# A change to a kernel

A Trainium2 kernel in raw Bass. Each change is traced through the code before it is run; then its result is given, and at the end why.

## The inputs

From the reference program:

~~~python
D_MODEL = 2048
BATCH = 1
SEQ = 512
DEPTH = 2
N_EVEN = (DEPTH + 1) // 2
N_ODD = DEPTH // 2
RMS_EPS = 1e-6
DA_HEADS = 8
DA_QK_DIM = 64
DA_V_DIM = 2 * DA_QK_DIM
DA_WIDTH = DA_HEADS * DA_V_DIM
DA_QK_WIDTH = DA_HEADS * 2 * DA_QK_DIM
DA_QBLOCK = 128
GD_HEADS = 8
GD_DK = 128
GD_DV = 128
GD_WIDTH = GD_HEADS * GD_DV
GD_QKV = 2 * GD_HEADS * GD_DK + GD_WIDTH
GD_CONV = 4
GD_CHUNK = 64
EVEN_MIX = DA_WIDTH + GD_WIDTH
EV_A_END = 2 * DA_QK_WIDTH + 2 * DA_WIDTH
EV_SPLITS = (DA_QK_WIDTH, 2 * DA_QK_WIDTH, 2 * DA_QK_WIDTH + DA_WIDTH, EV_A_END, EV_A_END + GD_QKV, EV_A_END + GD_QKV + GD_WIDTH, EV_A_END + GD_QKV + GD_WIDTH + GD_HEADS)
EVEN_IN = EV_A_END + GD_QKV + GD_WIDTH + 2 * GD_HEADS
SW_HEADS = 32
SW_KV_HEADS = 4
SW_GROUP = SW_HEADS // SW_KV_HEADS
SW_HEAD_DIM = 64
SW_WIDTH = SW_HEADS * SW_HEAD_DIM
SW_KV_WIDTH = SW_KV_HEADS * SW_HEAD_DIM
SW_WINDOW = 128
ODD_SPLITS = (SW_WIDTH, SW_WIDTH + SW_KV_WIDTH, SW_WIDTH + 2 * SW_KV_WIDTH)
def setup_inputs(seed: int = 0) -> dict:
    key = jax.random.key(seed)
    ks = jax.random.split(key, 21)
    f32 = jnp.float32
    d = D_MODEL
    def nrm(k, shape, s):
        return jax.random.normal(k, shape, f32) * s
    dt = jnp.exp(jax.random.uniform(ks[14], (N_EVEN, GD_HEADS), f32, math.log(1e-3), math.log(1e-1)))
    return {
        'x': nrm(ks[0], (BATCH, SEQ, d), 1.0),
        'c': nrm(ks[1], (BATCH, d), 1.0),
        'norm_w': 1.0 + nrm(ks[2], (DEPTH, d), 0.02),
        'ada_w': nrm(ks[3], (DEPTH, d, 3 * d), 0.5 * d ** -0.5),
        'ada_b': nrm(ks[4], (DEPTH, 3 * d), 0.02),
        'ev_w_in': nrm(ks[5], (N_EVEN, d, EVEN_IN), d ** -0.5),
        'ev_w_out': nrm(ks[6], (N_EVEN, EVEN_MIX, d), EVEN_MIX ** -0.5),
        'ev_lam_q1': nrm(ks[7], (N_EVEN, DA_QK_DIM), 0.1),
        'ev_lam_k1': nrm(ks[8], (N_EVEN, DA_QK_DIM), 0.1),
        'ev_lam_q2': nrm(ks[9], (N_EVEN, DA_QK_DIM), 0.1),
        'ev_lam_k2': nrm(ks[10], (N_EVEN, DA_QK_DIM), 0.1),
        'ev_diff_norm': 1.0 + nrm(ks[11], (N_EVEN, DA_V_DIM), 0.02),
        'ev_conv_w': nrm(ks[12], (N_EVEN, GD_CONV, GD_QKV), GD_CONV ** -0.5),
        'ev_A_log': jnp.log(jax.random.uniform(ks[13], (N_EVEN, GD_HEADS), f32, 1.0, 16.0)),
        'ev_dt_bias': dt + jnp.log(-jnp.expm1(-dt)),
        'ev_delta_norm': 1.0 + nrm(ks[15], (N_EVEN, GD_DV), 0.02),
        'od_w_in': nrm(ks[16], (N_ODD, d, ODD_IN), d ** -0.5),
        'od_w_out': nrm(ks[17], (N_ODD, SW_WIDTH, d), SW_WIDTH ** -0.5),
        'od_sinks': nrm(ks[18], (N_ODD, SW_HEADS), 0.5),
        'final_norm_w': 1.0 + nrm(ks[19], (d,), 0.02),
    }
def setup_inputs(seed=0):
    import zlib
    import numpy as np
    out = dict(_drawn_inputs(seed))
    spreads = {}
    factors = {'norm_w': 8.0,
     'ada_b': 3.316,
     'ev_lam_q1': 64.0,
     'ev_lam_k1': 64.0,
     'ev_lam_q2': 8.0,
     'ev_lam_k2': 8.0,
     'ev_diff_norm': 8.0,
     'ev_A_log': 3.03,
     'ev_delta_norm': 8.0,
     'od_sinks': 64.0,
     'final_norm_w': 8.382}
    for name, (base, spread) in spreads.items():
        noise = np.random.default_rng([zlib.crc32(name.encode()), seed]).standard_normal(out[name].shape)
        drawn = base * np.exp(spread * noise) if base else spread * noise
        out[name] = jnp.asarray(drawn.astype(out[name].dtype))
    for name, factor in factors.items():
        out[name] = (out[name] * factor).astype(out[name].dtype)
    return out
~~~

## The kernel

This version passes the check below. Parts that the changes do not touch are left out, as marked.

~~~python
from contextlib import ExitStack
import numpy as np
import concourse.bass as bass
from concourse import mybir
F32 = mybir.dt.float32
F32R = mybir.dt.float32r
ALU = mybir.AluOpType
ACT = mybir.ActivationFunctionType
AX = mybir.AxisListType.X
P = 128
D = 2048
T = 512
KC = D // P
# ... lines 14 to 18 left out
NH0 = 8
NC0 = 8
SEC0 = [5, 4, 6, 7, 0, 1, 2, 3]
N_EARLY = 6
# ... lines 23 to 28 left out
SPARE = {(0, 0): 1}
DIRECT = (2, 6, 10, 14)
ADDED = [k for k in range(KC) if k not in DIRECT]
STREAM0 = [(h, c) for h in range(NH0) for c in range(NC0) if not (c == 3 and h < N_EARLY)]
AT0 = {hc: n for n, hc in enumerate(STREAM0)}
NG1 = 4
GH = 8
SLOTS = 8
# ... lines 37 to 77 left out
def build(nc, t, debug=None):
    ctx = ExitStack()
    with ctx:
        def sb(name, shape, dt=F32, where=ctx):
            return where.enter_context(nc.sbuf_tensor(name, shape, dt))
        def sem(name):
            return ctx.enter_context(nc.semaphore(name))
        mov_hi = sb("mov_hi", [P, KC * T], F32R)
        mov_lo = sb("mov_lo", [P, KC * T], F32R)
        res = sb("res", [P, KC * T])
# ... lines 88 to 91 left out
        ones = sb("ones", [P, P])[:]
        ADA_W = 512
        ada_t = sb("ada_t", [P, 4 * ADA_W])
        ada_acc = sb("ada_acc", [P, ADA_W])
        params = sb("params", [P, PARAM_W])
        cols, conv_w, ada_b, dtb, alog, sink = [params[:, a:a + w] for a, w in PARAM_AT.values()]
        mod = sb("mod", [P, 96])
        modA = sb("modA", [P, 32])
        silu_c = sb("silu_c", [P, KC])
# ... lines 101 to 208 left out
        SA0, SA1, TR, OA, GO, GW = bank[2:8]
# ... lines 210 to 216 left out
        tanh_c = sem("tanh_c")
# ... lines 218 to 225 left out
        hn_ok = sem("hn_ok")
# ... lines 227 to 236 left out
        ada_col = sem("ada_col")
# ... lines 238 to 245 stand in the diff
        proj = sem("proj")
# ... lines 247 to 253 left out
        gates_ok = sem("gates_ok")
# ... lines 255 to 315 left out
        dy_ok = sem("dy_ok")
# ... lines 317 to 334 left out
        t1_ok = sem("t1_ok")
# ... lines 336 to 351 left out
        def wait(eng, s, v):
            if v > 0:
                eng.wait_ge(s, v)
# ... lines 355 to 360 left out
                self.eng.wait_ge(self.sem, self.n)
# ... lines 362 to 368 stand in the diff
        EW = 2 * NB_E * P
# ... lines 370 to 382 left out
        Q = [slice(32 * q, 32 * q + 32) for q in range(4)]
# ... lines 384 to 399 left out
        C_NORM, C_FIN, C_DIFF, C_DELTA = 16, 48, 64, 65
        LATE = [k for k in range(KC) if k % NH0 < NH0 - 1] + [KC - 1, NH0 - 1]
        DA_S, DA_B, DA_C, DA_T = (0, 0, 0, 13), (0, 5, 8, 13), (4, 7, 12, 15), (8, 8, 13, 18)
# ... lines 403 to 409 stand in the diff
        SCAN = ((None, 59, 61), (63, 65, 67), (68, 70, 72), (73, 75, 77))
# ... lines 411 to 414 left out
        L1_T = [[(16 * w + 17, 16 * w + 20) for w in range(4)] for g in range(NG1)]
        L1_V = [[16 * w + 25 for w in range(3)] + [73] for g in range(NG1)]
        L1_T[-1][3], L1_V[-1][3] = (66, 67), 69
        KV_SPLIT = {4: 3}
# ... lines 419 to 425 stand in the diff
            return {s: left.get(s, []) + own.get(s, []) for s in {*left, *own}}
# ... lines 427 to 432 left out
        IN_BASE = 16 * len(SPARE)
# ... lines 434 to 441 left out
        def _(sp):
            sp.dma_start(params[:], t["params"]).then_inc(in_par, 16)
            for q in range(4):
                sp.dma_start(res[:, q * 4 * T:(q + 1) * 4 * T], t["x_t"][q]).then_inc(in_x[q], 16)
            def load_w(it, m, n0):
                if it * m + n0 < 2:
                    sp.wait_ge(wle_ok, 7 + n0)
                wait(sp, w_lo_ok, it * (4 * m) + 4 * (n0 - 1))
                sp.dma_start(w_raw[w_ring(n0)][:], w_pack[bass.ds(it * m + n0, 1), :, :].rearrange("a p c -> (a p) c"))\
                    .then_inc(in_w[w_ring(n0)], 16)
            def first_ada(n, q):
                (e, h), before = PIECES[n], LAST_PIECE.get(PIECES[n][0] - 1, -1)
                if e > 0 and q in UNITS[before]:
                    sp.wait_ge(ada_p_used, P_USED[before] + UNITS[before].index(q) + 1)
# ... lines 456 to 459 left out
            def early_w(e):
                wait(sp, wle_ok, e - 1)
# ... lines 462 to 481 left out
            load_w(0, 0, 1)
# ... lines 483 to 495 stand in the diff
                        sp.wait_ge(g_spilled, 16)
# ... lines 497 to 501 left out
            def out_loads(i, n0, nxt, xr_, base):
                for c in range(2):
                    wait(sp, res_ok, i * 2 + (base + c - 1))
                    n = 2 * i + c
                    sp.dma_start(xr_[c][:, 0:T], x_spill[n] if base else t["x_t"][n // 4, :, n % 4 * T:n % 4 * T + T])\
# ... lines 507 to 523 stand in the diff
            for i in range(6):
# ... lines 525 to 538 left out
            def group_loads(g):
                for c in range(1, 9):
                    if c == 2:
                        wait(sp, s1_ok, g * GH)
                        for r in range(2):
# ... lines 544 to 550 stand in the diff
            sp.wait_ge(spilled, 16 * 16)
            load_w(0, 2, N_OUT1 + 1)
            load_w(0, 2, N_OUT1 + 2)
            sp.wait_ge(y1_ok, 4 * NG1)
# ... lines 555 to 569 left out
        def _(pe):
# ... lines 571 to 594 left out
            def ada_products(n, q):
                if q == UNITS[n][0]:
                    wait(pe, ada_col_out, n)
                pe.wait_ge(*in_piece(n, q))
                for j in range(4):
                    kk = 4 * q + j
# ... lines 601 to 609 left out
            def early(e, part):
                kk, k = part // 2, 2 * e + part // 2
# ... lines 612 to 625 left out
            for i, k in enumerate(DIRECT):
                pe.wait_ge(sq_ok, k + 1)
                mm(OA, ones, hh[i % 2][:], start=(i == 0), stop=False).then_inc(ss_d, 1)
# ... lines 629 to 632 left out
            mm(OA, ones, sqx[:], start=False, stop=True).then_inc(ss_k, 1)
# ... lines 634 to 734 left out
            def inverse_u(h, l):
                settle()
                pe.wait_ge(w_ok[l], h + 1)
                blocks(SA0, lambda q, i, c: Y[Q[q], c], lambda q, i, c: XX[Q[q], 1, c]).then_inc(u_ok[l], 1)
            def last_y(h):
                settle()
                pe.wait_ge(xlast_ok, h + 1)
                for i in range(TT):
                    for q in (0, 2):
                        c = slice(32 * i, 32 * i + 32)
                        ins = mm(SA0[Q[q + 1], c], MT[Q[q], i, 32:64], XX[Q[q], 0, c], start=True, stop=True,
                                 tile_position=(32 * q, 32 * q + 32))
                ins.then_inc(y_ok, 1)
            def last_z(h):
                settle()
                pe.wait_ge(yev_ok, h + 1)
                for i in range(TT):
                    c = slice(32 * i, 32 * i + 32)
                    for q in (0, 2):
                        mm(SA1[Q[q], P + 32 * i:P + 32 * i + 32], Y[Q[q + 1], c], XX[Q[q + 1], 1, c], start=True, stop=True,
                           tile_position=(32 * q + 32, 32 * q))
# ... lines 756 to 780 left out
            def solve(h, c):
                if c == 0:
                    settle()
                    wait(pe, gy_ok, h)
# ... lines 785 to 804 left out
            def scores(h, b):
                if b == 0:
                    pe.wait_ge(aqk_ok, h * 2 + 2)
                    pe.wait_ge(off_ok[3], h + 1)
                elif b == 2 and h < NH0 - 1:
                    pe.wait_ge(vtok_ok, h + 1)
                    if h == 0:
                        pe.wait_ge(gates_ok, 2)
                    wait(pe, dy_ok, h)
                elif b > 1 or h == NH0 - 1:
                    pe.wait_ge(da_t, h * 8 + 2 * b)
                    if h < NH0 - 1:
                        pe.wait_ge(ATev_ok, h * 4 + 2)
                E, a = P * (b + 1), DA_S_AT[b] if h < NH0 - 1 else 0
                for m, dst in enumerate(DA_BANKS[b] if h < NH0 - 1 else (SA0, SA1)):
                    mm(dst[:, a:a + E], aq[R[m], b * P:b * P + P], ak[R[m], 0:E], start=True, stop=True).then_inc(sc_ok, 1)
            def turn(h, b):
# ... lines 822 to 828 left out
                    ins = nc.tensor.transpose((SA0 if b < 2 and h < NH0 - 1 else TR)[:, j:j + P], plane(h, b)[0][0][:, j:j + P], ident)
# ... lines 830 to 855 stand in the diff
                        if slot is not None and slot // (8 * SLOTS) == first // (8 * SLOTS):
                            st.setdefault(slot - first, []).append(lambda c=c, product=product: product(h, c))
            def tail_stages(h):
                st = {}
                scan_stages(h, st, 8 * SLOTS)
                for b in range(TT):
                    last = h == NH0 - 1
# ... lines 863 to 870 stand in the diff
                st = {24: [g_rows] if h == 0 else [],
                      22: [lambda: k_tokens(h)], 26: [lambda: kk_products(h)],
# ... lines 873 to 880 stand in the diff
                        st.setdefault(slot, []).append(lambda l=l, product=product: product(h, l))
                st.setdefault(INV[3][0], []).append(lambda: last_y(h))
                st.setdefault(INV[3][1], []).append(lambda: last_z(h))
                return st
            def head(h, before=None):
# ... lines 886 to 890 left out
                    st.update({8: [gates_turn], 18: [gates_sums]})
# ... lines 892 to 898 stand in the diff
                    p = proj_part(h, s)
                    if p is not None:
                        n = AT0[h, 0] + p // SLOTS
# ... lines 902 to 914 left out
                              first=KC, order=LATE)
# ... lines 916 to 923 stand in the diff
                for c in range(2):
                    if first:
                        proj_slot(n0 + c, 2, i, SLOTS - 1, first=KC, order=LATE)
# ... lines 927 to 934 stand in the diff
            out_chunks(0, N_OUT0, 0, True, False, osq)
# ... lines 936 to 970 left out
            def scores1(g, w):
# ... lines 972 to 975 left out
                wait(pe, t1_ok, 16 * g + 4 * w)
                wait(pe, ev1_ok, g * GH + 2 * w)
                for n in range(4):
                    for half_ in range(2):
                        q0, k0 = n * P + 64 * half_, n % 2 * 256 + 64 * half_
                        for r in range(2):
                            ins = mm(SC1[n // 2][r][R[half_], k0:k0 + 192], q1[R[r], w * T + q0:w * T + q0 + 64],
                                     kcur[R[r], q0:q0 + 192], start=True, stop=True, tile_position=(64 * r, 64 * half_))
                    if n % 2 == 1:
                        ins.then_inc(s1_ok, 1)
# ... lines 986 to 993 stand in the diff
                    ins = nc.tensor.transpose((TR, OA)[u % 2][:, n * P:n * P + P], pr[u % 2][:, n * P:n * P + P], ident)
                ins.then_inc(tr1_ok, 1)
            def values1(g, w):
# ... lines 997 to 1007 left out
                for n in range(1, 4):
                    for half_, out in enumerate((GO, TR)):
                        q0 = n * P + 64 * half_
                        for r in range(2):
# ... lines 1012 to 1020 stand in the diff
                    st.setdefault(L1_T[g][w][0], []).append(lambda w=w: turn1(g, 2 * w))
# ... lines 1022 to 1028 stand in the diff
                for s in range(8 * SLOTS):
                    for f in st.get(s, []):
# ... lines 1031 to 1095 left out
        def _(act):
            f = nc.scalar.activation
            step = Chain(act, a_step)
            def split_hi(n0, m, it, q):
                r = w_ring(n0)
                if q == 0:
# ... lines 1102 to 1104 left out
                    wait(act, proj, it * m + (n0 - 1))
# ... lines 1106 to 1108 left out
            f(silu_c[:], cols[:, 0:KC], ACT.Tanh, scale=0.5).then_inc(tanh_c, 1)
            nc.scalar.preload_act_table_set("natural_log_exp_and_others")
            for k in range(KC):
                if k in DIRECT:
                    buf = hh[DIRECT.index(k) % 2]
                    wait(act, ss_d, DIRECT.index(k) - 1)
                else:
                    buf = added_buf(ADDED.index(k))
                    wait(act, sqx_ok, ADDED.index(k) - 3)
                if k % 4 == 0:
                    act.wait_ge(in_x[k // 4], 16)
                f(buf[:], res[:, k * T:k * T + T], ACT.Square).then_inc(sq_ok, 1)
# ... lines 1121 to 1123 left out
            def affine(k, A, B, buf):
                act.wait_ge(hn_ok, k + 1)
# ... lines 1126 to 1128 left out
            rstd(rstd0[:], OA, 1.0 / D).then_inc(rstd_ok, 1)
            def early_hi(e):
                act.wait_ge(in_w[e % 2], 16 * (e // 2 + 1))
                wait(act, proj_e, e - 1)
# ... lines 1133 to 1145 left out
            f(ba_f[:], PJ[0], ACT.Copy).then_inc(ba_sb, 1)
            act.wait_ge(lo_ok, KC)
# ... lines 1148 to 1153 stand in the diff
                step(f(g_tmp[1][:], g_tmp[1][:], ACT.Exp))
                f(g_tmp[1][:], g_tmp[1][:], ACT.Ln, bias=1.0).then_inc(gsteps_a, 1)
            def gates_b():
# ... lines 1157 to 1159 left out
                f(egl[:].rearrange("p t h -> p (t h)"), OA[:, 96:128], ACT.Exp).then_inc(gsteps_a, 1)
# ... lines 1161 to 1166 left out
            def conv_tanh(h, i):
# ... lines 1168 to 1170 left out
                f((tmpK, tmpQ, tmpK)[i][:], (kbuf[h % 2], cq, cv)[i][:], ACT.Tanh, scale=0.5).then_inc(tanh_ok, 1)
            def q_square(h):
                act.wait_ge(silu_ok, silu_n(h, "q"))
                wait(act, osum_ok, h)
# ... lines 1175 to 1182 left out
            def z_tanh(h, c):
# ... lines 1184 to 1186 left out
                f(tmpK[:], PJ[w_ring(n0)], ACT.Tanh, scale=0.5).then_inc(tanh_ok, 1)
            def aqk_out(h, i):
                n0 = AT0[h, 4 + i]
                act.wait_ge(proj, n0 + 1)
                f((aq, ak)[i][:], PJ[w_ring(n0)], ACT.Copy, scale=(0.125, 1.0)[i]).then_inc(aqk_ok, 1)
# ... lines 1192 to 1208 left out
            def y_copy(h):
                act.wait_ge(y_ok, h * 3 + 3)
                f(Y[Q[1], :], SA0[Q[1], 0:P], ACT.Copy)
                f(Y[Q[3], :], SA0[Q[3], 0:P], ACT.Copy).then_inc(yev_ok, 1)
# ... lines 1213 to 1215 left out
            def new_values(h, c):
                act.wait_ge(U_ok, h * 4 + c + 1)
                f(vnew[:], GW[:, 2 * P:3 * P], ACT.Copy, scale=khalf[:, c:c + 1]).then_inc(vn_ok, 1)
# ... lines 1219 to 1225 left out
            def exps(h, b):
                E = plane_cols(h, b)
                pb, s_ = plane(h, b)
                for m in range(2):
                    act.wait_ge(da_m, h * 8 + (2 * b + m + 1))
                    f(pb[m][:, E], pb[m][:, E], ACT.Exp, scale=-1.0, bias=s_[:, m:m + 1],
                      accum_out=s_[:, 2 + m:3 + m]).then_inc(da_p, 1)
# ... lines 1233 to 1242 left out
            def att_square(h):
                act.wait_ge(pv_ok, h + 1)
                f(pa[1][:], OA, ACT.Square).then_inc(dsq_ok, 1)
# ... lines 1246 to 1250 left out
            def norm_rstd(h):
                act.wait_ge(slo_ok, h * 2 + 2)
                for n, (buf, out, bias, ready) in enumerate(((tA, SA0, OEPS, grn_ok), (pa[1], SA1, LEPS, drn_ok))):
                    act.wait_ge(sums_ok, h * 2 + n + 1)
                    step(f(buf[:], out, ACT.Ln, scale=1.0 / P, bias=small[:, bias:bias + 1]))
                    f(buf[:], buf[:], ACT.Exp, scale=-0.5).then_inc(ready, 1)
            def tail_stages(h):
                st = {}
                for b in range(TT):
                    last = h == NH0 - 1
# ... lines 1261 to 1358 left out
            for k in range(KC):
                act.wait_ge(hn_ok, KC + k + 1)
                f(mov_hi[:, k * T:k * T + T], (h1 + osq)[k % 4][:], ACT.Identity, bias=mod[:, 48 + k:48 + k + 1]).then_inc(hi_ok, 1)
# ... lines 1362 to 1372 left out
            def z1_tanh(g, w):
# ... lines 1374 to 1377 left out
                f(u1[:], PJ[w_ring(n0)], ACT.Tanh, scale=0.5).then_inc(th1_ok, 1)
            def q1_copy(g, w):
                n0 = N_L1 + 2 * w
                act.wait_ge(proj, g * 8 + (n0 + 1))
                f(q1[:, w * T:w * T + T], PJ[w_ring(n0)], ACT.Copy, scale=0.125).then_inc(q1_ok, 1)
            def exps1(g, u):
                act.wait_ge(m1_ok, g * GH + u + 1)
                for n in range(4):
                    f(pr[u % 2][:, n * P:n * P + P], pr[u % 2][:, n * P:n * P + P], ACT.Exp,
                      scale=-1.0, bias=st1[u % 2][:, n:n + 1], accum_out=st1[u % 2][:, 4 + n:5 + n])
# ... lines 1388 to 1412 left out
            def split_y1(ks):
                for k in ks:
                    act.wait_ge(y1_ok, k + 1)
                    f(mov_hi[:, k * T:k * T + T], res[:, k * T:k * T + T], ACT.Copy).then_inc(hi_ok, 1)
# ... lines 1417 to 1423 left out
            def final_scale(i, c):
                n = 2 * i + c
                if n < N_POOL:
                    act.wait_ge(osq_ok, KC + n + 1)
                    f(res[:, n * T:n * T + T], res[:, n * T:n * T + T], ACT.Copy,
                      scale=cols[:, C_FIN + n:C_FIN + n + 1]).then_inc(fsc_ok, 1)
# ... lines 1430 to 1435 left out
            for p, (t0, t1) in enumerate(PARTS):
                for c in range(2):
# ... lines 1438 to 1441 left out
                    f(osq2[c][:, t0:t1], res[:, k * T + t0:k * T + t1], ACT.Square).then_inc(sq_part, 1)
                act.wait_ge(oss_ok, p + 2)
                step(f(rs2[0][:, t0:t1], (TR, OA)[p][:, t0:t1], ACT.Ln, scale=1.0 / D, bias=EPS))
                f(GO[:, t0:t1], rs2[0][:, t0:t1], ACT.Exp, scale=-0.5).then_inc(frs_ok[0], 1)
                f(rs2[1][:, t0:t1], rs2[0][:, t0:t1], ACT.Exp, scale=-0.5).then_inc(frs_ok[1], 1)
        @block.vector
        def _(dve):
# ... lines 1449 to 1459 left out
            dve.wait_ge(tanh_c, 1)
# ... lines 1461 to 1484 stand in the diff
                V.tensor_tensor((hh + sq)[k % 4][:], res[:, k * T:k * T + T], rstd0[:], ALU.mult).then_inc(hn_ok, 1)
# ... lines 1486 to 1489 left out
            def norm1(k):
                if k >= 4:
                    dve.wait_ge(lo_ok, 2 * KC + k - 3)
                V.scalar_tensor_tensor(out=(h1 + osq)[k % 4][:], in0=res[:, k * T:k * T + T], scalar=modA[:, KC + k:KC + k + 1],
                                       in1=rstd1[:], op0=ALU.mult, op1=ALU.mult).then_inc(hn_ok, 1)
            def split_lo1(k):
                dve.wait_ge(hi_ok, 2 * KC + k + 1)
                V.scalar_tensor_tensor(out=mov_lo[:, k * T:k * T + T], in0=(h1 + osq)[k % 4][:], scalar=mod[:, 48 + k:48 + k + 1],
                                       in1=mov_hi[:, k * T:k * T + T].bitcast(F32), op0=ALU.add, op1=ALU.subtract).then_inc(lo_ok, 1)
            ada_acc_of = lambda e: (ada_acc, ada_row)[e % 2][:]
            def early_ada(n, q):
                e, acc = PIECES[n][0], ada_acc_of(PIECES[n][0])[:, piece_cols(n)]
                if q == 0:
                    dve.wait_ge(silu_c_ok, 1)
                    wait(dve, ada_col, LAST_PIECE.get(e - 2, -1) + 1)
# ... lines 1505 to 1517 left out
            for m, k in enumerate(ADDED):
                if m > 0:
                    dve.wait_ge(sq_ok, k + 1)
                    wait(dve, sqx_ok, m - 1)
                    V.tensor_tensor(sqx[:], sqx[:], added_buf(m)[:], ALU.add).then_inc(sqx_ok, 1)
            def lam_sums():
# ... lines 1524 to 1526 left out
                V.tensor_reduce(small[:, 8:10], lamp[:].rearrange("p (a c) -> p a c", a=2), AX, ALU.add).then_inc(gsteps, 1)
# ... lines 1528 to 1549 left out
            for n, (e, h) in enumerate(PIECES):
# ... lines 1551 to 1557 left out
                if UNITS[n][0] == 0:
                    wait(dve, ada_col, LAST_PIECE.get(e - 2, -1) + 1)
                    V.tensor_copy(acc, GW[:, piece_cols(n)]).then_inc(ada_row_ok, 1)
                else:
                    dve.wait_ge(ade_used, D_USED[n + 1])
                    V.tensor_tensor(acc, GW[:, piece_cols(n)], acc, ALU.add).then_inc(ada_row_ok, 1)
# ... lines 1564 to 1567 left out
                V.scalar_tensor_tensor(out=modA[:, k2], in0=mod[:, KC + ks[0]:KC + ks[-1] + 1], scalar=1.0,
                                       in1=cols[:, C_NORM + ks[0]:C_NORM + ks[-1] + 1],
                                       op0=ALU.add, op1=ALU.mult).then_inc(modA_ok, 1)
# ... lines 1571 to 1725 left out
            def inverse_level(h, l):
# ... lines 1727 to 1744 left out
                else:
# ... lines 1746 to 1748 left out
                    V.tensor_scalar(tile4(X64[:])[Q[1], :, 0:32], tile4(SA1[Q[1], 0:P]), -1.0, None, ALU.mult).then_inc(xfin_ok, 1)
# ... lines 1750 to 1752 left out
            def right_side(h, c):
                dve.wait_ge(ws_ok, h * 3 + c)
                r = rhs[:, c * P:c * P + P]
                V.scalar_tensor_tensor(out=r, in0=GW[:, 0:P], scalar=c_kg[:, c, h:h + 1], in1=r,
                                       op0=ALU.mult, op1=ALU.add).then_inc(rhs_ok, 1)
            def new_state(h, c):
# ... lines 1759 to 1762 left out
                V.scalar_tensor_tensor(out=S[:], in0=S[:], scalar=egl[:, c, h:h + 1],
                                       in1=GW[:, P:2 * P], op0=ALU.mult, op1=ALU.add).then_inc(S_ok, 1)
# ... lines 1765 to 1782 left out
            def combine(h, b):
# ... lines 1784 to 1789 left out
                V.scalar_tensor_tensor(out=pb[0][:, E], in0=pb[1][:, E], scalar=s_[:, 7:8], in1=pb[0][:, E],
                                       op0=ALU.mult, op1=ALU.add).then_inc(da_a, 1)
# ... lines 1792 to 1797 left out
            def tail_stages(h):
                st = {}
                scan_stages(h, st, 8 * SLOTS)
# ... lines 1801 to 1808 stand in the diff
                st.setdefault(LAST_VALUES if last else 19, []).insert(0, lambda: sums_in(h))
                st.setdefault(LAST_VALUES + 1 if last else 21, []).append(lambda: sums_lo(h))
                st.setdefault(29, []).append(lambda: gated(h, OA, pa[1], WSUB, 0, drn_ok, dy_ok))
# ... lines 1812 to 1831 left out
            def head(h, before=None):
# ... lines 1833 to 1836 left out
                else:
                    for slot, stage in ((9, gates_a), (12, gates_b), (19, gates_c), (21, gates_d)):
                        st[slot] = [stage] + st.get(slot, [])
# ... lines 1840 to 1847 stand in the diff
                        split_y(1)
                    p = proj_part(h, s)
                    if p is not None and p % 2 == 1:
                        split_lo(AT0[h, 0] + p // SLOTS + 1, 0, 0, p % SLOTS // 2)
# ... lines 1852 to 1858 stand in the diff
                    split_y(5)
            head(0)
# ... lines 1861 to 1874 stand in the diff
                if s in LAST_W:
                    split_lo(N_OUT0 + 1, 0, 0, LAST_W.index(s))
            split_y(KC - 2)
            split_y(KC - 1)
            def add_square(n, base, osq_):
                seen = (KC - 2) * (base // KC)
                dve.wait_ge(osq_ok, base + n + 1)
# ... lines 1882 to 1884 left out
                V.tensor_tensor(acc[:], acc[:], osq_[n % 2][:], ALU.add).then_inc(acc_ok, 1)
            def out_chunks(i, n0, base, xr_, xbase, gate, osq_, last_n=False, after=None, split=False):
                for c in range(2):
                    for q in range(4):
                        if not (last_n and c == 1) and not (split and c == 0):
                            split_lo(n0 + c + 1, 2, i, q)
# ... lines 1891 to 1901 stand in the diff
                                           scalar=mod[:, bass.ds(i * 2 + (gate + c), 1)], in1=xr_[c][:, 0:T],
                                           op0=ALU.mult, op1=ALU.add).then_inc(res_ok, 1)
                    if after is not None:
                        after(i, c)
            out_chunks(0, N_OUT0, 0, xr, 0, 32, osq, split=True)
# ... lines 1907 to 1923 stand in the diff
                if k >= 1:
# ... lines 1925 to 1938 left out
            def z1_silu(g, c):
                dve.wait_ge(th1_ok, g * 4 + c + 1)
                V.scalar_tensor_tensor(out=res[:, bass.ds(g * (4 * T) + c * T, T)], in0=u1[:], scalar=1.0,
                                       in1=PJ[w_ring(N_L1 + 2 * c + 1)], op0=ALU.add, op1=ALU.mult).then_inc(z1_ok, 1)
            blk = lambda ap: ap.rearrange("p (n c) -> p n c", n=4)
            def biased1(g, w, hf):
                dve.wait_ge(s1_ok, 8 * g + 2 * w + hf + 1)
                for r in range(2):
                    if g + w + hf > 0:
                        dve.wait_ge(mn1_ok, 16 * g + 4 * w + 2 * hf - 1 + r)
                    V.scalar_tensor_tensor(out=both[r][:], in0=dist1[:, hf * 512:hf * 512 + 512],
                                           scalar=con("slope1")[:, g * GH + 2 * w + r:g * GH + 2 * w + r + 1],
                                           in1=SC1[hf][r], op0=ALU.mult, op1=ALU.subtract).then_inc(t1_ok, 1)
                if hf == 0:
                    wait(dve, tr1_ok, GH * g + 2 * w)
                for r in range(2):
                    dve.wait_ge(t1_ok, 16 * g + 4 * w + 2 * hf + r + 1)
# ... lines 1956 to 1992 left out
            def group_stages(g):
                st = {14: [lambda: v_group(g)]}
                for w in range(4):
# ... lines 1996 to 1998 left out
                    st.setdefault(16 * w + 9, []).append(lambda w=w: biased1(g, w, 0))
                    st.setdefault(16 * w + 10, []).append(lambda w=w: biased1(g, w, 1))
                    st.setdefault(16 * w + 11, []).append(lambda w=w: maxima1(g, w, 0))
# ... lines 2002 to 2008 stand in the diff
                for s in range(8 * SLOTS):
# ... lines 2010 to 2016 left out
                    if g == NG1 - 1 and s == 8 * SLOTS - 1:
# ... lines 2018 to 2025 stand in the diff
                    dve.wait_ge(hi_ok, 3 * KC + k + 1)
                    V.tensor_tensor(mov_lo[:, k * T:k * T + T], res[:, k * T:k * T + T],
# ... lines 2028 to 2033 left out
            normalize1(NG1 - 1, 7)
            split_y1(range(6, 8))
# ... lines 2036 to 2042 stand in the diff
            split_y1(range(12, 14))
            split_lo(N_OUT1 + 1, 0, 0, 3)
# ... lines 2045 to 2051 stand in the diff
            for q in range(4):
                split_lo(N_OUT1 + KC - 1, 0, 0, q)
            add_square(KC - 3, KC, osq2)
            for p, (t0, t1) in enumerate(PARTS):
                for c in range(2):
                    k = KC - 2 + c
                    dve.wait_ge(part_ok, 2 * p + c + 1)
                    dve.wait_ge(in_xr[c], 16 * 16 + IN_BASE)
                    V.scalar_tensor_tensor(out=res[:, k * T + t0:k * T + t1], in0=PJ[w_ring(N_OUT1 + k)][:, t0:t1],
                                           scalar=mod[:, 80 + k:80 + k + 1], in1=xr2[c][:, t0:t1],
                                           op0=ALU.mult, op1=ALU.add).then_inc(res_part, 1)
# ... lines 2063 to 2081 left out
    return np.ascontiguousarray(np.concatenate(parts, axis=1)), np.ascontiguousarray(np.concatenate(lam, axis=1))
def turned_tokens(x):
    return np.ascontiguousarray(np.asarray(x, np.float32)[0].T.reshape(4, 4, P, T).transpose(0, 2, 1, 3)).reshape(4, P, 4 * T)
def packed_weights(w_in0, w_out0, w_in1, w_out1):
# ... lines 2086 to 2091 left out
    for n, (w, at) in enumerate(cols):
        out[n] = w[:, at:at + P].reshape(KC, P, P).transpose(1, 0, 2)
    first = np.empty((8, P, 2, NB_E, P), np.float32)
    for b, at in enumerate([8208 - P] + [SEC0[3] * 1024 + h * P for h in range(N_EARLY)]):
        first[:, :, :, b, :] = w_in0[:, at:at + P].reshape(8, 2, P, P).transpose(0, 2, 1, 3)
# ... lines 2097 to 2103 stand in the diff
    return first.reshape(32, P, 2048), np.ascontiguousarray(late).reshape(16 * 8, P, 1024)
def turned_back(out):
    halves = [out[:, KC * a:KC * b].reshape(P, KC, b - a).transpose(2, 1, 0).reshape(b - a, D) for a, b in ((0, 256), (256, 512))]
    return np.ascontiguousarray(np.concatenate(halves, axis=0))[None]
def kernel(**inputs):
    import concourse.bacc as _bacc
    from concourse.bass_utils import run_bass_kernel_spmd as _run
    nc = _bacc.Bacc("TRN2", target_bir_lowering=False, num_devices=1)
    arrays = {"x_t": turned_tokens(inputs["x"])}
# ... lines 2113 to 2118 stand in the diff
    build(nc, t)
    r = _run(nc, [{f"in_{name}": a for name, a in arrays.items()}], core_ids=[0])
    return turned_back(r.results[0]["out_0"])
~~~

## The check

Each version is built for the chip and then run in the instruction-level simulator with its race detector on. The run must end, and the outputs must be finite and agree with the reference within bounds. A version can fail by a data race, a semaphore race, a deadlock, NaN or inf, wrong values, a read of memory that it has not written, or a refusal by the build. The simulator fills memory that was never written with NaN and refuses most reads of bytes that still belong to an earlier tile. The race detector takes semaphore waits and drains, with what follows from them, as order. Queue order serves between TensorE's matmuls and transposes, except in the row-tile case below; on another engine it does not order a compute instruction's write after an earlier compute instruction's read, whatever the distance. It also counts as data races, when nothing orders them, two engines on one PSUM bank and 32-partition quadrant, reads included; two matmuls from different row tiles of one tiling mode into one bank and quadrant; and two Pool instructions in which different Q7 cores both read or both write the same 16 partitions, the cores being counted from each operand's start partition. A wait on an engine's compute instruction covers its earlier compute instructions. Most reads of SBUF or PSUM bytes last written under another tensor's name are refused, padding included.

## Change 1, to the kernel above

~~~diff
--- before.py
+++ after.py
@@ -238,8 +238,7 @@
         ada_col_out = sem("ada_col_out")
         in_ada = [sem(f"in_ada{i}") for i in range(2)]
         ada_used = sem("ada_used")
-        ada_sum = sem("ada_sum")
-        ada_out = sem("ada_out")
+        in_row = sem("in_row")
         in_w = [sem(f"in_w{i}") for i in range(2)]
         w_hi_ok = sem("w_hi_ok")
         w_lo_ok = sem("w_lo_ok")
@@ -362,7 +361,14 @@
         QEPS = P * EPS ** 0.5
         N_POOL = 5
         ADA_AT = [32 + 4 * b for b in (0, 1, 2, 3, 8, 9, 10, 11, 4, 5, 6, 7, 12, 13, 14, 15)]
-        B_OUT0, B_L1 = NH0, NH0 + 4
+        N_LATE, LATE_FROM, LATE_SLOTS = 128, 6, 5 * 8 * SLOTS - 14
+        late_slot = [LATE_FROM + p * LATE_SLOTS // N_LATE for p in range(N_LATE)]
+        def block_slot(n):
+            if n < 0:
+                return -1
+            h, c = STREAM0[n]
+            return h * NC0 * SLOTS + (SLOTS * c if h >= N_EARLY or c < 3 else 24 + 10 * (c - 4))
+        c_row, c_tanh = res[:, 4 * T:8 * T], res[:, 0:4 * T]
         OUT_D, OUT_P = [(5, 7), (7, 9), (9, 11), (11, 13), (13, 16)], [(0, 1), (1, 2), (2, 3), (3, 4), (4, 5)]
         N_OUT0 = len(STREAM0)
         N_KV, N_L1, N_OUT1 = N_OUT0 + KC, N_OUT0 + KC + 4, N_OUT0 + KC + 36
@@ -403,7 +409,6 @@
         LAST_S, LAST_C, LAST_T = (-2, 0, 3, 4), (0, 2, 4, 6), (2, 4, 7, 8)
         LAST_HI, LAST_LO = {1: 3, 4: 4, 6: 5, 8: 6}, {1: 3, 4: 4, 7: 5, 9: 6}
         LAST_W = (0, 3, 5, 7)
-        LAST_ADA = 10
         DA_S_AT = (0, P, 0, 0)
         DA_BANKS = ((SA0, SA1), (SA0, SA1), (OA[:, P:4 * P], TR), (SA0, SA1))
         SLOT_VALUES, LAST_VALUES, LAST_SUMS = 19, 9, 11
@@ -419,7 +424,6 @@
         SC1 = ((SA0, SA1), (GW, OA))
         TAIL1 = [((0, 0), (0, 1))] + [((1, n), (0, n + 2)) for n in range(5)] + [((1, 5),)]
         SPLIT1 = [range(4, 6), range(6, 8), range(8, 10), range(10, 12), range(12, 14), range(14, 15), range(15, 16)]
-        L1_ADA = (2, 4, 5, 6)
         def merged(own, before):
             left = {s - 8 * SLOTS: fs for s, fs in before.items() if s >= 8 * SLOTS}
             own = {s: fs for s, fs in own.items() if s < 8 * SLOTS}
@@ -483,13 +487,19 @@
             sp.wait_ge(ada_p_used, P_USED[-1])
             sp.wait_ge(ade_used, D_USED[-1])
             def ada_pair(n):
-                wait(sp, ada_used, 2 * n - 2)
+                wait(sp, ada_used, n - 1)
                 sp.dma_start(ada_t[:, n % 2 * 2 * ADA_W:(n % 2 + 1) * 2 * ADA_W], ada_late[n]).then_inc(in_ada[n % 2], 16)
+            sp.wait_ge(hn_ok, KC)
+            sp.dma_start(c_row, t["c_row"]).then_inc(in_row, 16)
+            for n in range(2):
+                ada_pair(n)
             def head_loads(h):
                 for c in range(NC0):
                     if (h, c) in AT0 and not (c == 0 and h == 0):
                         load_w(0, 0, AT0[h, c] + 1)
-                    ada_pair(8 * h + c)
+                    for n in range(2, N_LATE):
+                        if (h, c) in AT0 and block_slot(AT0[h, c] - 1) <= late_slot[n - 2] < block_slot(AT0[h, c]):
+                            ada_pair(n)
                     if c == 3 and h == 0:
                         sp.wait_ge(grow_ok, 1)
                         sp.dma_start(g_spill[:, :], kd[0:NH0, :]).then_inc(g_spilled, 16)
@@ -507,17 +517,12 @@
                         .then_inc(in_xr[c], 16)
                     if n > 0 and (nxt or n < KC - 2):
                         load_w(i, 2, n0 + c + 2)
-                    if not base and n > 0:
-                        ada_pair(8 * B_OUT0 + 2 * n)
-                        ada_pair(8 * B_OUT0 + 2 * n + 1)
             def out_stores(i):
                 for c in range(2):
                     sp.wait_ge(res_ok, i * 2 + (c + 1))
                     sp.dma_start(x_spill[bass.ds(i * 2 + c, 1), :, :].rearrange("a p t -> (a p) t"),
                                  res[:, bass.ds(i * (2 * T) + c * T, T)]).then_inc(spilled, 16)
             load_w(0, 2, N_OUT0 + 1)
-            for n in range(2):
-                ada_pair(8 * B_OUT0 + n)
             load_w(0, 2, N_OUT0 + 2)
             sp.wait_ge(dy_ok, NH0)
             out_loads(0, N_OUT0, True, xr, 0)
@@ -544,7 +549,6 @@
                             sp.dma_start(kcur[R[r], P:P + T],
                                          k_spill[bass.ds(g * 64, 64), :]).then_inc(in_kv, 16)
                     load_w(g, 8, N_L1 + c)
-                    ada_pair(8 * (B_L1 + g) + c - 1)
             group_loads(0)
             for g in range(1, NG1):
                 group_loads(g)
@@ -830,26 +834,12 @@
                 ins.then_inc(at_ok, 1)
             def values(h):
                 pe.wait_ge(ATev_ok, h * 4 + 4)
-                pe.wait_ge(ada_out, h + 1)
+                wait(pe, dy_ok, h)
                 for b in range(TT):
                     for j in range(b + 1):
                         a = (b * (b + 1) // 2 + j) * P
                         ins = mm(OA[:, b * P:b * P + P], vtok[:, j, :], AT[:, a:a + P], start=(j == 0), stop=(j == b))
                 ins.then_inc(pv_ok, 1)
-            def ada_stage(b, out):
-                pe.wait_ge(ada_used, 16 * (b + 1))
-                wait(pe, ada_out, b)
-                for j in range(4):
-                    for q in range(4):
-                        ins = mm(out[Q[q], j:j + 1], ada_acc[:, j * P + 32 * q:j * P + 32 * q + 32], ones[:, 0:1], start=True, stop=True,
-                                 tile_position=(0, 32 * q))
-                ins.then_inc(ada_sum, 1)
-            def head_ada(h):
-                if h == 0:
-                    pe.wait_ge(gates_ok, 2)
-                else:
-                    pe.wait_ge(dy_ok, h)
-                ada_stage(h, OA)
             def scan_stages(h, st, first):
                 for c, slots in enumerate(LAST_SCAN if h == NH0 - 1 else SCAN):
                     for slot, product in zip(slots, (scan_a, solve, scan_b)):
@@ -863,8 +853,6 @@
                     if not last or b > 0:
                         st.setdefault((LAST_S if last else DA_S)[b], []).append(lambda b=b: scores(h, b))
                     st.setdefault((LAST_T if last else DA_T)[b], []).append(lambda b=b: turn(h, b))
-                if not last:
-                    st[0].append(lambda: head_ada(h))
                 st.setdefault(LAST_VALUES if last else SLOT_VALUES, []).append(lambda: values(h))
                 return st
             def head_stages(h):
@@ -873,8 +861,6 @@
                       48: [lambda: v_tokens(h)],
                       I0 + 22: [lambda: across_y(h)], I0 + 24: [lambda: across_z(h)],
                       60: [lambda: av_tokens(h)]}
-                if h == NH0 - 1:
-                    st[62] = [lambda: head_ada(h)]
                 scan_stages(h, st, 0)
                 for l in (1, 2):
                     for slot, product in zip(INV[l], (inverse_y, inverse_z, inverse_u)):
@@ -892,7 +878,7 @@
                 if before is not None:
                     st[23] = [lambda: norm_sums(before)]
                 if h == NH0 - 1:
-                    st[8 * SLOTS + LAST_S[0]].append(lambda: scores(h, 0))
+                    st.setdefault(8 * SLOTS + LAST_S[0], []).append(lambda: scores(h, 0))
                 for s in range(NC0 * SLOTS):
                     for f in st.get(s, []):
                         f()
@@ -916,8 +902,6 @@
             def row_sums(stage, osq_):
                 pe.wait_ge(acc_ok, (KC - 2) * (stage + 1))
                 mm(TR, ones, (sqa0, sqa1)[stage][:], start=True, stop=False)
-                if stage == 0:
-                    ada_stage(B_OUT0 + 3, OA)
                 pe.wait_ge(osq_ok, KC * (stage + 1))
                 mm(TR, ones, osq_[1][:], start=False, stop=True).then_inc(oss_ok, 1)
             def out_chunks(i, n0, base, first, last, osq_):
@@ -927,8 +911,6 @@
                     else:
                         for s in range(SLOTS):
                             proj_slot(n0 + c, 2, i, s, (res_ok, i * 2 + (base + c - 1)))
-                            if s == 1 and c == 0 and i % 2 == 0:
-                                ada_stage(B_OUT0 + i // 2 - 1, OA)
                 if last:
                     row_sums(0, osq_)
             pe.wait_ge(dy_ok, NH0)
@@ -986,8 +968,6 @@
             def turn1(g, u):
                 pe.wait_ge(r1_ok, g * GH + u + 1)
                 wait(pe, ev1_ok, g * GH + u - 1)
-                if u == 7:
-                    pe.wait_ge(ada_out, B_L1 + g + 1)
                 if u % 2 == 0:
                     wait(pe, y1_ok, g * 4 + u // 2)
                 for n in range(4):
@@ -1012,9 +992,6 @@
                             ins = mm(out[R[r], n * 64:n * 64 + 64], vcur[R[half_], n - 1, :], prT[r][R[half_], T + q0:T + q0 + 64],
                                      start=False, stop=(n == 3), tile_position=(64 * half_, 64 * r))
                 ins.then_inc(pv1_ok, 1)
-            def ada1(g):
-                pe.wait_ge(t1_ok, 16 * g + 16)
-                ada_stage(B_L1 + g, OA)
             def group_stages(g):
                 st = {}
                 for w in range(4):
@@ -1022,7 +999,6 @@
                     st.setdefault(L1_T[g][w][1], []).append(lambda w=w: turn1(g, 2 * w + 1))
                     st.setdefault(L1_V[g][w], []).append(lambda w=w: values1(g, w))
                     st.setdefault(16 * w + 9, []).append(lambda w=w: scores1(g, w))
-                st[L1_T[g][3][0]].append(lambda: ada1(g))
                 return st
             def group(g, before=None):
                 st = merged(group_stages(g), group_stages(before) if before is not None else {66: [v_second]})
@@ -1148,6 +1124,8 @@
             for h, (buf, bank_) in enumerate(zip(hh + sq + [sqx, rstd0], (PJ[1], SA0, SA1, TR, GO, OA))):
                 act.wait_ge(proj_e, 9 + h)
                 f(buf[:], bank_, ACT.Tanh, scale=0.5).then_inc(tanh_ok, 1)
+            act.wait_ge(in_row, 16)
+            f(c_tanh, c_row, ACT.Tanh, scale=0.5).then_inc(tanh_c, 1)
             def gates_a():
                 act.wait_ge(gsteps, 2)
                 f(g_tmp[0][:], ba_t[:, :, 0:8], ACT.Tanh, scale=0.5)
@@ -1461,24 +1439,13 @@
             step(V.scalar_tensor_tensor(out=silu_c[:], in0=silu_c[:], scalar=1.0, in1=cols[:, 0:KC],
                                         op0=ALU.add, op1=ALU.mult))
             V.tensor_scalar(silu_c[:], silu_c[:], 0.5, None, ALU.mult).then_inc(silu_c_ok, 1)
-            def ada_tile(kk):
-                w, c = ada_t[:, kk % 4 * ADA_W:(kk % 4 + 1) * ADA_W], silu_c[:, kk:kk + 1]
-                if kk == 0:
-                    ins = V.tensor_scalar(ada_acc[:], w, c, None, ALU.mult)
-                else:
-                    ins = V.scalar_tensor_tensor(out=ada_acc[:], in0=w, scalar=c, in1=ada_acc[:], op0=ALU.mult, op1=ALU.add)
-                ins.then_inc(ada_used, 1)
-            def ada_next(b, kk):
-                dve.wait_ge(in_ada[kk // 2 % 2], IN_BASE + 64 * b + 16 * (kk // 4 + 1))
-                if kk > 0:
-                    dve.wait_ge(ada_used, 16 * b + kk)
-                else:
-                    wait(dve, ada_sum, b)
-                ada_tile(kk)
-            def ada_finish(b, out):
-                dve.wait_ge(ada_sum, b + 1)
-                c = slice(ADA_AT[b], ADA_AT[b] + 4)
-                V.tensor_tensor(mod[:, c], out[:, 0:4], ada_b[:, c], ALU.add).then_inc(ada_out, 1)
+            def ada_piece(p):
+                w, at = ada_t[:, p % 2 * 1024:p % 2 * 1024 + 1024], ADA_AT[p // 8] + p // 2 % 4
+                dve.wait_ge(in_ada[p % 2], IN_BASE + 16 * (p // 2 + 1))
+                wait(dve, ada_used, p)
+                V.tensor_tensor_reduce(out=w, in0=w, in1=c_row[:, p % 2 * 1024:p % 2 * 1024 + 1024], scale=0.5,
+                                       scalar=(mod if p % 2 else ada_b)[:, at:at + 1], op0=ALU.mult, op1=ALU.add,
+                                       accum_out=mod[:, at:at + 1]).then_inc(ada_used, 1)
             def norm0(k):
                 if k >= 4:
                     dve.wait_ge(lo_ok, k - 3)
@@ -1801,8 +1768,6 @@
                 last = h == NH0 - 1
                 for b in range(1 if last else 0, TT):
                     st.setdefault((LAST_S if last else DA_B)[b], []).append(lambda b=b: biased(h, b))
-                if not last:
-                    st[0].append(lambda: ada_finish(h, OA))
                 for b in range(TT):
                     st.setdefault((LAST_C if last else DA_C)[b], []).append(lambda b=b: combine(h, b))
                 st.setdefault(25, []).append(lambda: gated(h, GO, tA, WDN, NH0, grn_ok, gy_ok))
@@ -1840,8 +1805,12 @@
                 for s in range(NC0 * SLOTS):
                     for g in st.get(s, []):
                         g()
-                    if s % 4 == 0:
-                        ada_next(h, s // 4)
+                    if h == 0 and s == 4:
+                        dve.wait_ge(tanh_c, 2)
+                        step(V.scalar_tensor_tensor(out=c_row, in0=c_tanh, scalar=1.0, in1=c_row, op0=ALU.add, op1=ALU.mult))
+                    for p in range(N_LATE):
+                        if late_slot[p] == h * NC0 * SLOTS + s:
+                            ada_piece(p)
                     if h == NH0 - 1 and s == 8 * SLOTS - 2:
                         biased(h, 0)
                         split_y(0)
@@ -1852,7 +1821,6 @@
                 if h == NH0 - 1:
                     split_y(2)
                     split_y(3)
-                    ada_finish(h, OA)
                 z_silu(h, 7)
                 if h == NH0 - 1:
                     split_y(4)
@@ -1861,14 +1829,9 @@
             for h in range(1, NH0):
                 head(h, h - 1)
             tail = tail_stages(NH0 - 1)
-            def ada_four(n):
-                for kk in range(n % 4 * 4, n % 4 * 4 + 4):
-                    ada_next(B_OUT0 + n // 4, kk)
             for s in range(max(tail) + 1):
                 for g in tail.get(s, []):
                     g()
-                if s == LAST_ADA:
-                    ada_four(0)
                 if s in LAST_LO:
                     split_y(2 * LAST_LO[s])
                     split_y(2 * LAST_LO[s] + 1)
@@ -1891,11 +1854,6 @@
                     if 2 * i + c >= 2:
                         add_square(2 * i + c - 1, base, osq_)
                     n = 2 * i + c
-                    if base == 0:
-                        if n % 4 == 0 and n > 0:
-                            ada_finish(B_OUT0 + n // 4 - 1, OA)
-                        if n > 0:
-                            ada_four(n)
                     dve.wait_ge(proj, i * 2 + (n0 + c + 1))
                     dve.wait_ge(in_xr[c], i * 16 + (xbase + 16) + IN_BASE)
                     V.scalar_tensor_tensor(out=res[:, bass.ds(i * (2 * T) + c * T, T)], in0=PJ[w_ring(n0 + c)],
@@ -1907,17 +1865,16 @@
             for i in range(6):
                 out_chunks(i + 1, N_OUT0, 0, xr, 0, 32, osq)
             out_chunks(7, N_OUT0, 0, xr, 0, 32, osq)
+            dve.wait_ge(ada_used, N_LATE)
             V.scalar_tensor_tensor(out=modA[:, KC:2 * KC], in0=mod[:, 64:80], scalar=1.0,
                                    in1=cols[:, C_NORM + KC:C_NORM + 2 * KC], op0=ALU.add, op1=ALU.mult)\
                 .then_inc(modA_ok, 1)
             V.memset(kcur[:, 0:P], 0.0)
             split_lo(N_KV + 1, 0, 0, 0)
-            ada_finish(B_OUT0 + 3, OA)
             for q in (1, 2):
                 split_lo(N_KV + 1, 0, 0, q)
             dve.wait_ge(rstd_ok, 2)
             dve.wait_ge(modA_ok, len(PIECES) + 1)
-            dve.wait_ge(ada_out, B_OUT0 + 4)
             for k in range(KC + 1):
                 if k < KC:
                     norm1(k)
@@ -2002,7 +1959,6 @@
                     st.setdefault(16 * w + 12, []).append(lambda w=w: maxima1(g, w, 1))
                     st.setdefault(16 * w + 15, []).append(lambda w=w: normalize1(g, 2 * w))
                     st.setdefault(16 * w + 16, []).append(lambda w=w: normalize1(g, 2 * w + 1))
-                st[L1_T[g][3][0]].append(lambda: ada_finish(B_L1 + g, OA))
                 return st
             def group(g, before=None):
                 st = merged(group_stages(g), group_stages(before) if before is not None else {66: [v_second]})
@@ -2018,8 +1974,6 @@
                         split_y1(range(2, 4))
                     elif s % 2 == 1:
                         split_lo(N_L1 + s // SLOTS + 1, 8, g, s % SLOTS // 2)
-                    if s % 16 in L1_ADA:
-                        ada_next(B_L1 + g, s // 16 * 4 + L1_ADA.index(s % 16))
                 z1_silu(g, 3)
             def split_y1(ks):
                 for k in ks:
@@ -2036,7 +1990,6 @@
             split_lo(N_OUT1 + 1, 0, 0, 1)
             split_y1(range(8, 10))
             turn1_parts(NG1 - 1, 6)
-            ada_finish(B_L1 + NG1 - 1, OA)
             split_lo(N_OUT1 + 1, 0, 0, 2)
             split_y1(range(10, 12))
             turn1_parts(NG1 - 1, 7)
@@ -2045,7 +1998,6 @@
             split_y1(range(14, 15))
             gated1(NG1 - 1, 3)
             split_y1(range(15, 16))
-            dve.wait_ge(ada_out, 16)
             out_chunks(0, N_OUT1, KC, xr2, 8 * 16, 80, osq2, split=True)
             for i in range(6):
                 out_chunks(i + 1, N_OUT1, KC, xr2, 8 * 16, 80, osq2)
@@ -2097,7 +2049,7 @@
     return out.reshape(len(cols), P, KC * P), first.reshape(8, P, 2 * NB_E * P)
 def packed_ada(w):
     first = w[0, :, 0:2 * D].reshape(4, 4, P, 2, 8, 256).transpose(4, 0, 2, 1, 3, 5)
-    late = np.concatenate([w[0, :, 2 * D:3 * D], w[1, :, D:2 * D], w[1, :, 0:D], w[1, :, 2 * D:3 * D]], axis=1).reshape(KC // 2, 2, P, 16, 512).transpose(3, 0, 2, 1, 4)
+    late = np.concatenate([w[0, :, 2 * D:3 * D], w[1, :, D:2 * D], w[1, :, 0:D], w[1, :, 2 * D:3 * D]], axis=1).T.reshape(64, P, 2, 1024).transpose(0, 2, 1, 3)
     first = np.ascontiguousarray(first).reshape(8, 4, P, 2048)
     for e in {e for e, h in PIECES if h is not None}:
         first[e] = first[e].reshape(4, P, 4, 2, 2, P).transpose(0, 1, 4, 2, 3, 5).reshape(4, P, 2048)
@@ -2113,6 +2065,7 @@
     arrays["params"], arrays["lam"] = packed_params(inputs)
     arrays["w_pack"], arrays["w_early"] = packed_weights(*(np.asarray(inputs[n])[0] for n in ("ev_w_in", "ev_w_out", "od_w_in", "od_w_out")))
     arrays["ada_first"], arrays["ada_late"] = packed_ada(np.asarray(inputs["ada_w"]))
+    arrays["c_row"] = np.ascontiguousarray(np.broadcast_to(np.asarray(inputs["c"], np.float32).reshape(1, -1), (P, D)))
     arrays["consts0"], arrays["consts1"], arrays["consts2"] = constants()
     t = {name: nc.dram_tensor(f"in_{name}", list(a.shape), F32, kind="ExternalInput").ap() for name, a in arrays.items()}
     t["out"] = nc.dram_tensor("out_0", [P, KC * T], F32, kind="ExternalOutput").ap()
~~~

### Trace

1. Hunks in diff order.
- Semaphores: `ada_sum` and `ada_out` go; `in_row` comes.
- Constants: `N_LATE` 128, `late_slot`, `block_slot`, `c_row = res[:, 4T:8T]`, `c_tanh = res[:, 0:4T]`. `LAST_ADA` and `L1_ADA` go.
- SP: `ada_pair` waits `n - 1`; the `c_row` load follows `hn_ok`; pairs are spread by `block_slot`; pairs in out_loads and group_loads go.
- PE: every `ada_stage` (bank OA, `ada_acc`) goes; `values` waits `dy_ok`; `st[62]` becomes a setdefault; the `ada_out` wait in `turn1` goes.
- ACT: tanh of `c_row` into `c_tanh`, `tanh_c` to 2.
- DVE: `ada_piece` (tensor_tensor_reduce) replaces `ada_tile`, `ada_next` and `ada_finish`; `c_row` becomes c(1+tanh); `ada_used` is awaited at `N_LATE` before modA.
- Host: `ada_late` repacked; `c_row` added.

2. Host layout. The concatenation is [2048, 8192]; `.T.reshape(64, P, 2, 1024).transpose(0, 2, 1, 3)` gives [64, 2, P, 1024], then [128, P, 1024]. Piece p holds 128 output columns (block p//2) on partitions, half p%2 of k along the row. p=0: block 0, k 0..1023, column `ADA_AT[0]+0` = 32. p=77: block 38, upper half, `ADA_AT[9]+2` = 54. p=127: block 63, `ADA_AT[15]+3` = 95. The old code put 512-column group b at `ADA_AT[b]`, four columns of 128 each. The mapping agrees.

3. Arithmetic. `c_row` becomes c·(1+tanh(c/2)), and `scale=0.5` makes it silu. The even piece starts from `ada_b[:, at]`, the odd one from `mod[:, at]`. With scale on the product and scalar as the reduction's start, the sum is bias plus dot product. The builder's text for this instruction is not printed, and the Trainium skill does not give its formula; a scaled start would be a value error. The operands are fp32 SBUF on 128 partitions; the output over `in0` is the identical range.

4. Ring of `ada_t`. Pair n overwrites half n%2, and must follow piece n-2. `ada_used >= n-1` says pieces 0..n-2 finished. n=2 waits 1, n=127 waits 126. Piece p waits `in_ada[p%2] >= 16 + 16*(p//2+1)`: p=0 32, p=1 32, p=127 1040. The old formula started at the same `IN_BASE + 16` on both semaphores, so the base stands. Pair n+2 is issued only after piece n consumed pair n, so no two DMAs share a semaphore in flight, which is the hazard the Trainium skill's DMA page describes. The first two pairs follow `P_USED[-1]` and `D_USED[-1]`.

5. `res` reuse at entry. norm0 reads all of `res`, and `hn_ok >= KC` precedes the `c_row` DMA. The squares on ACT precede `rstd_ok`, hence hn_ok. ACT waits `in_row` 16, so its write to `res[:, 0:4T]` follows those reads too. DVE waits `tanh_c` 2 at slot 4 of head 0, and `step` waits on its own instruction, so the in-place `c_row` write is complete before piece 0 at slot 6. The first `tanh_c >= 1` wait cannot see the second increment, which comes after hn_ok.

6. Does anything else write `res` while `c_row` lives? x is reloaded from `x_t` in `out_loads`, so `res` does get other data in layer 0; layer 1 shows z1 kept there. The layer 0 `z_silu` body is left out. SEC0[7] = 3 is the attention gate, made at the end of a head; offset 0 in `gated(h, OA, ...)` and NH0 for the delta part suggest column h for it, 8+h for delta. On that reading head 4's `z_silu(4, 7)` is the first to touch 4T. Last piece: 6 + 127*306//128 = 309, slot 53 of head 4, ahead of it. DVE queue order alone does not order write after read, but waits at scan slots 59 and 61, and tanh of block c=7, lie between. `c_tanh` is finished at slot 4 of head 0. The printed lines give no collision.

7. SP order. Block A's iteration issues `load_w(A+1)`, then pairs whose piece n-2 lies in [block_slot(A-1), block_slot(A)). load_w needs block A-1 split, done in block A-2's slots, earlier than the pairs. Each pair waits for a slot earlier than the piece that consumes it. All 126 are covered up to late_slot[125] = 304 = head 4 slot 48, issued before c=7 (bs 54).

8. Special trip: head 0, c=3 is not in AT0, yet SP waits `grow_ok` and `g_spilled` there. late_slot: 6, 8, 10, 13, 15, 17, 20, 22, 25. Pair 7 (piece 5, slot 17) belongs to A=3, which is (0, 4), after that wait. Piece 7 is at DVE slot 22. So DVE stops at slot 22 until SP passes `grow_ok`. PE emits `g_rows` at slot 24; to reach it PE needs projections of block 2 (split in slots 8 to 15), `k_tokens` at 22 and gates (DVE slot 19 at the latest). None printed needs DVE past slot 22. Who copies the rows into `kd` and raises `grow_ok` is left out: on ACT the wait resolves, on DVE after slot 22 it is a cycle. That line is not printed, so the question stays open as a risk. ACT's own `split_hi` for block 4 needs a load after the same wait, so the passing code must already copy before it.

9. OA without ada. `values(h)` waits `dy_ok >= h`, meaning gated(h-1) finished reading OA. For h=0 the gates' use of OA is covered by `gates_ok` 2 in `scores(0, 2)`, earlier at slot 0. Scores in `OA[:, P:4P]` are consumed before `ATev_ok` h*4+4. h=7 waits `dy_ok` 7. Closed.

10. Layer 1 OA. `turn1(g, 7)` writes OA; its scores were read by biased1 before `r1_ok`, as for u=1, 3, 5, which never had the extra wait. `scores1(g, 0)` waits `t1_ok` and `ev1_ok`. First use follows `dy_ok` NH0. Row sums use TR only.

11. Consumers of mod. Gate columns 32..47 are pieces 0..31, covered by piece 32's `ada_used` wait on DVE. modA waits 128; ACT's `mod[:, 48+k]` follows `hn_ok` KC+k+1, after that. Columns 80..95 likewise. Every wait on `ada_sum` and `ada_out` in the diff is removed with its increments. `st[0]` on DVE is read through `get`; on PE `scores` at 0 stays; slot 62 uses setdefault.

12. Startup cycle? SP stops on `hn_ok` KC after `load_w(0, 0, 1)`; norm0 needs x, rstd and earlier splits, not later loads. ACT reaches the new tanh after `proj_e` 14, before its heads. Closed on printed lines.

13. Weighing. The arithmetic, ring counts, OA handover and mod reads close. The riskiest new access is `c_row` in `res` beside layer 0 writes, closed by slot 309 lying before head 4's end gate. The remaining danger is the SP wait on `grow_ok` ahead of pair 7, which would be a deadlock if its producer sits on DVE after slot 22; no printed line shows that. The forecast is a pass, with deadlock as the main alternative.

Verdict before the run: it passes the check (chance of passing: 64 in 100).

### Result

The version passed the check. It also gave the right result on a Trainium2 chip.

## Why change 1 passed

A near version deadlocked:

~~~text
DeadlockException: Deadlock detected!
simulate(): machine quiescent with 17 timeline(s) still parked — deadlock:
  Core 0: DVE waits for SP, SP waits for DVE.
  Core 0: DVE is stuck at I-14261 (EventSemaphore, just before kernel.py:1441): in_ada1 (Sem132) is 192 and must be >= 208. SP I-212 (DMACopy, kernel.py:486) would add 16, but comes 1 instruction after I-210, where SP is stuck; 52 more instructions would add to it.
  Core 0: SP is stuck at I-210 (DMACopy, kernel.py:449): w_lo_ok (Sem138) is 30 and must be >=
~~~

From that version to this one:

~~~diff
--- before.py
+++ after.py
@@ -364,4 +364,9 @@
         N_LATE, LATE_FROM, LATE_SLOTS = 128, 6, 5 * 8 * SLOTS - 14
         late_slot = [LATE_FROM + p * LATE_SLOTS // N_LATE for p in range(N_LATE)]
+        def block_slot(n):
+            if n < 0:
+                return -1
+            h, c = STREAM0[n]
+            return h * NC0 * SLOTS + (SLOTS * c if h >= N_EARLY or c < 3 else 24 + 10 * (c - 4))
         c_row, c_tanh = res[:, 4 * T:8 * T], res[:, 0:4 * T]
         OUT_D, OUT_P = [(5, 7), (7, 9), (9, 11), (11, 13), (13, 16)], [(0, 1), (1, 2), (2, 3), (3, 4), (4, 5)]
@@ -494,5 +499,5 @@
                         load_w(0, 0, AT0[h, c] + 1)
                     for n in range(2, N_LATE):
-                        if late_slot[n - 2] // SLOTS == h * NC0 + c - 2:
+                        if (h, c) in AT0 and block_slot(AT0[h, c] - 1) <= late_slot[n - 2] < block_slot(AT0[h, c]):
                             ada_pair(n)
                     if c == 3 and h == 0:
~~~

SP issues weight loads and ada pairs on one queue, so a pair placed behind a load whose wait needs later DVE work closes a cycle. Heads below `N_EARLY` lack a c = 3 block, so not all block starts are multiples of 8: by `block_slot`, c = 5, 6 and 7 start at slots 34, 44 and 54 of such a head.

The near version placed pairs by `late_slot[n - 2] // SLOTS == h * NC0 + c - 2`. Its message has DVE needing `in_ada1` 208, which by `IN_BASE + 16 * (p // 2 + 1)` is piece 23, at slot 60. Pair 23 hangs on piece 21, slot 56; 56 // 8 = 7 puts it at (1, 1), after `load_w(0, 0, 9)`. By the code that load waits `w_lo_ok` 32 (the message cuts the bound off). It stands at 30: DVE has done two of block 7's four splits, in block 6's slots 54 to 63, and cannot go on.

Here `block_slot(AT0[h, c] - 1) <= late_slot[n - 2] < block_slot(AT0[h, c])` gives 54 <= 56 < 64, so pair 23 follows `load_w(0, 0, 8)` at (1, 0). That waits only 28, met before slot 54. In general the load before a pair needs splits made one block earlier than the piece that frees its half. The code and message decide this; the version also ran right on the chip.

The trace in hindsight. Step 7 decided it: "load_w needs block A-1 split, done in block A-2's slots, earlier than the pairs" is the order that the near version broke. Its recount stands: late_slot[125] = 304, head 4 slot 48. One sentence of the trace is too wide: step 10's "Row sums use TR only" holds for `row_sums`, but the last norm reads its sums from `(TR, OA)[p][:, t0:t1]`, so OA holds row sums too. Nothing in the result turned on it. Step 13 ranked `c_row` in `res` as the riskiest access, while the near run failed at step 7's place.

Step 8's doubt, pair 7 behind `grow_ok` with piece 7 at slot 22, is settled: no cycle occurs. Step 3's formula for the reduction was a guess, and the right values settle it for `scale=0.5` with these operands. Step 6 rested on the left-out `z_silu` body and step 8 on the left-out producer of `grow_ok`; the pass shows neither causes a failure here.

To carry over. When loads for two consumers are interleaved on one issuing queue, check for each transfer that no wait ahead of it on that queue needs work that the consumer does only after it needs that transfer, using the consumer's real slot schedule where blocks are uneven.
